# A change to a kernel

A Trainium2 kernel in Tile for eight cores. Each change is traced through the code before it is run; then its result is given, and at the end why.

## The inputs

From the reference program:

~~~python
D_MODEL = 1024
BATCH = 1
SEQ = 512
DEPTH = 1
CHUNK = 64
EPS = 1e-6
HG_HEADS = 8
HG_DK = 128
HG_DV = D_MODEL // HG_HEADS
HG_WIDTH_K = HG_HEADS * HG_DK
HG_WIDTH_V = HG_HEADS * HG_DV
GDN_QK_HEADS = 8
GDN_V_HEADS = 16
GDN_DK = 128
GDN_DV = 128
GDN_WIDTH_K = GDN_QK_HEADS * GDN_DK
GDN_WIDTH_V = GDN_V_HEADS * GDN_DV
CONV_K = 4
D_FF = 2816
IN_SIZES = (HG_WIDTH_K, HG_WIDTH_K, HG_WIDTH_V, HG_WIDTH_V,
            GDN_WIDTH_K, GDN_WIDTH_K, GDN_WIDTH_V, GDN_V_HEADS, GDN_V_HEADS, GDN_WIDTH_V,
            D_MODEL, D_MODEL)
IN_WIDTH = sum(IN_SIZES)
kernel_name = "hgrn2_gdn_gated_macaron_block"
_drawn_inputs = setup_float32
def setup_float32(seed: int = 0) -> dict:
    key = jax.random.key(0)
    ks = jax.random.split(key, 20)
    f32 = jnp.float32
    L = DEPTH
    def dense(k, shape):
        return jax.random.normal(k, shape, f32) * shape[-2] ** -0.5
    def gain(k, shape):
        return 1.0 + 0.05 * jax.random.normal(k, shape, f32)
    A = jax.random.uniform(ks[8], (L, GDN_V_HEADS), f32, 1.0, 16.0)
    dt = jnp.exp(jax.random.uniform(ks[9], (L, GDN_V_HEADS), f32, math.log(1e-3), math.log(1e-1)))
    dt_bias = dt + jnp.log(-jnp.expm1(-dt))
    return {
        "x": jax.random.normal(ks[0], (BATCH, SEQ, D_MODEL), f32),
        "ffn1_norm": gain(ks[1], (L, D_MODEL)),
        "ffn1_w_in": dense(ks[2], (L, D_MODEL, 2 * D_FF)),
        "ffn1_w_out": dense(ks[3], (L, D_FF, D_MODEL)),
        "mix_norm": gain(ks[4], (L, D_MODEL)),
        "w_in": dense(ks[5], (L, D_MODEL, IN_WIDTH)),
        "hgrn_lb_logits": 0.5 * jax.random.normal(ks[6], (L + 1, HG_WIDTH_K), f32),
        "hgrn_out_norm": gain(ks[7], (L, HG_DV)),
        "gdn_conv_w": 0.5 * jax.random.normal(ks[10], (L, CONV_K, 2 * GDN_WIDTH_K + GDN_WIDTH_V), f32),
        "gdn_a_log": jnp.log(A),
        "gdn_dt_bias": dt_bias,
        "gdn_out_norm": gain(ks[11], (L, GDN_DV)),
        "w_branch_hgrn": dense(ks[12], (L, HG_WIDTH_V, D_MODEL)),
        "w_branch_gdn": dense(ks[13], (L, GDN_WIDTH_V, D_MODEL)),
        "w_out": dense(ks[14], (L, D_MODEL, D_MODEL)),
        "ffn2_norm": gain(ks[15], (L, D_MODEL)),
        "ffn2_w_in": dense(ks[16], (L, D_MODEL, 2 * D_FF)),
        "ffn2_w_out": dense(ks[17], (L, D_FF, D_MODEL)),
        "final_norm": gain(ks[18], (D_MODEL,)),
    }
def setup_float32(seed=0):
    import zlib
    import numpy as np
    out = dict(_drawn_inputs(seed))
    spreads = {}
    factors = {'hgrn_lb_logits': 3.155, 'hgrn_out_norm': 3.602, 'gdn_out_norm': 3.592, 'ffn2_norm': 3.122}
    for name, (base, spread) in spreads.items():
        noise = np.random.default_rng([zlib.crc32(name.encode()), seed]).standard_normal(out[name].shape)
        drawn = base * np.exp(spread * noise) if base else spread * noise
        out[name] = __import__('jax').numpy.asarray(drawn.astype(out[name].dtype))
    for name, factor in factors.items():
        out[name] = (out[name] * factor).astype(out[name].dtype)
    return out
def setup_inputs():
    return {k: jnp.asarray(v).astype(jnp.bfloat16) for k, v in setup_float32(0).items()}
~~~

## The kernel

This version passes the check below. Parts that the changes do not touch are left out, as marked.

~~~python
import numpy as np
import ml_dtypes
from concourse import mybir, bass
F32 = mybir.dt.float32
BF = mybir.dt.bfloat16
AF = mybir.ActivationFunctionType
OP = mybir.AluOpType
AX = ("core_a", "core_b", "hbm")
G8 = [list(range(8))]
HALF = 256
NL = 7
OFF = dict(hq=0, hf=1024, hi=2048, hg=3072, gq=4096, gk=5120, gv=6144, ga=8192, gb=8208, gz=8224,
# ... lines 13 to 25 left out
def _consts():
    i = np.arange(128)
    P, T = np.meshgrid(i, i, indexing="ij")
    cols = {}
    cols["ident"] = (P == T).astype(np.float32)
    cols["ones"] = np.ones((128, 128), np.float32)
    mall = np.zeros((128, 8, 128), np.float32)
    hmask = np.zeros((128, 8, 128), np.float32)
    gmask = np.zeros((128, 7, 64), np.float32)
    for l in range(7):
        m = 1 << l
        mid = (T // (2 * m)) * 2 * m + m
        right = (T % (2 * m)) >= m
        mall[:, l] = np.where(right, (P >= mid) & (P <= T), (P > T) & (P < mid))
        pr = (P % (2 * m)) >= m
        same = (P // (2 * m)) == (T // (2 * m))
        hmask[:, l] = same & right & ~pr
        gmask[:, l] = -hmask[:, l][:, (i % (2 * m)) >= m]
    mall[:, 7] = P <= T
    hmask[:, 7] = P == T
    cols["mall"] = mall.reshape(128, -1)
# ... lines 47 to 57 stand in the diff
        o += v.shape[1]
    return np.concatenate(list(cols.values()), 1).astype(ml_dtypes.bfloat16), off
class Ev:
    def __init__(self):
        self.t = None
class Sched:
# ... lines 64 to 69 left out
    def spawn(self, gen, prio=0, t=0.0):
        self.n += 1
        st = dict(g=gen, prio=prio, t=t, join=0.0, eng=None, n=self.n)
        self.live.append(st)
# ... lines 74 to 86 left out
        ev.t = self.dma + 1.3
    def est(self, st):
# ... lines 89 to 91 left out
        if r == "J":
            return max(st["t"], st["join"])
        eng, dur, acq, rel, par = r
# ... lines 95 to 103 left out
    def run(self):
        while self.live:
# ... lines 106 to 124 left out
            eng, dur, acq, rel, par = st["req"]
# ... lines 126 to 129 left out
            for a in rel:
                self.slots[a].append(end + 0.15)
            if par:
# ... lines 133 to 137 left out
def S(eng, dur, acq=(), rel=(), par=False):
    return (eng, dur, (acq,) if isinstance(acq, str) else acq, (rel,) if isinstance(rel, str) else rel, par)
def pe(n, cols):
    return n * max(cols, 64) * 0.0005
def dv(n, x=1):
    return 0.07 + n / 960 / x
def ac(n):
    return 0.1 + n / 1200
def kernel(tc, ins, outs):
# ... lines 147 to 151 left out
    with tc.sbuf_pool(name="per", bufs=1) as per, \
            tc.sbuf_pool(name="wk", bufs=2) as wk, \
            tc.psum_pool(name="ps", bufs=1) as ps:
        def P(shape, dt, name):
            return per.tile(shape, dt, name=name)
        def W(shape, dt, name, bufs=2):
# ... lines 158 to 164 stand in the diff
        PE = nc.tensor
        PL = nc.gpsimd
        HB = HALF + 4
# ... lines 168 to 174 left out
        class Seg:
            def __init__(self, k, t0, n):
                self.k, self.t0, self.n, self.nb, self.b0 = k, t0, n, n // 128, t0 // 128
                self.sl = slice(t0, t0 + n)
                h, nb = t0 // HALF, self.nb
                off = (t0 % HALF) // 128
# ... lines 181 to 185 left out
        halves = [Seg(h, h * HALF, HALF) for h in range(2)]
        segs = [Seg(0, 0, 256), Seg(1, 256, 128), Seg(2, 384, 128)]
        allr = [rbig[:]] + [t[:] for t in rx + ryf]
        with tc.collective(replica_groups=G8, shared_outs=allr, sems=NSEM) as cc:
# ... lines 190 to 197 left out
            def cdma(depth=3, **kw):
# ... lines 199 to 203 left out
                chain.append(i)
# ... lines 205 to 210 left out
            C = P([128, carr.shape[1]], BF, "C")
            dma(out=C[:, 0:256], in_=cdram[:, 0:256])
            def cst(k):
                o, n = coff[k]
                return C[:, o:o + n]
            ident = cst("ident")
            ones = cst("ones")
# ... lines 218 to 276 left out
            def rsq(dst, src, mult, add, n):
                PL.tensor_scalar(out=dst, in0=src, scalar1=mult, scalar2=add, op0=OP.mult, op1=OP.add)
                PL.tensor_tensor(out=dst, in0=dst, in1=mhalf[:, 0:n], op=OP.pow)
# ... lines 280 to 285 left out
            nea = P([128, 2], F32, "nea")
            dtb = bcs[:, 258:260]
            s2 = P([128, 4, 512], BF, "s2")
            xss = P([128, 4], F32, "xss")
            xrs = P([128, 4], F32, "xrs")
            u1 = [P([128, 8, HALF], BF, f"u1{h}") for h in range(2)]
# ... lines 292 to 304 left out
            xoT = P([128, 512], BF, "xoT")
# ... lines 306 to 310 left out
            vh = P([128, 4, 128], BF, "vh")
            hfm = P([128, 4, 128], F32, "hfm")
            gab = P([128, 4, 4], F32, "gab")
            Sh = P([128, 128], BF, "Sh")
            Sg = P([128, 2, 128], BF, "Sg")
# ... lines 316 to 324 stand in the diff
            qkb = P([128, 2], F32, "qkb")
            bv = xt[:, 0, :].rearrange("p (b h t) -> p b h t", b=4, h=2)
            kend = xt[:, 1, :].rearrange("p (b h t) -> p b h t", b=4, h=2)
            qe = xt[:, 2, :].rearrange("p (b h t) -> p b h t", b=4, h=2)
            QKL = xt[:, 3, :].rearrange("p (b h t) -> p b h t", b=4, h=2)
            wTt = u1[1][:, 0:4, :].rearrange("p b (h t) -> p b h t", h=2)
            Ufin = u1[1][:, 4:8, :].rearrange("p b (h t) -> p b h t", h=2)
# ... lines 332 to 338 stand in the diff
            PL.memset(qkb[:, 1:2], 4e-6)
            PL.memset(zb[:], 0.0)
            V.memset(hbig[96:128, :], 0.0)
# ... lines 342 to 351 stand in the diff
            def fire(*k):
# ... lines 353 to 360 stand in the diff
                        t = max(min(sched.slots[k]), sched.now()) + 0.15 * i
                        if best is None or t < best[0]:
                            best = (t, k)
                return best[1] if best else "mx"
            def cp(eng, out, src, scale=None):
                if eng == "ACT":
                    act(out, src, AF.Copy, scale=1.0 if scale is None else scale)
                elif scale is None:
                    V.tensor_copy(out=out, in_=src)
                else:
                    V.tensor_scalar(out=out, in0=src, scalar1=scale, scalar2=None, op0=OP.mult)
            def hslice(h):
                return slice(h * HALF, (h + 1) * HALF)
            def g_gcol():
                yield S("PE", 0.1, "mx")
                pt = MX([128, 32], "ptn", BF)
                PE.transpose(pt[:, 0:8], rows[0:8, :], ident[0:8, 0:8])
                yield S("DVE", 0.1, (), "mx")
                V.tensor_copy(out=gcol1[:], in_=pt[:, 0:8])
            def g_small():
                yield S("PE", 0.1, "mx")
                pt2 = MX([128, 32], "ptn2", BF)
                PE.transpose(pt2[:, 0:28], rows[:, :], ident[0:28, 0:28])
# ... lines 384 to 386 left out
                fire("vc")
                yield S("PE", 0.2, "mx")
                pb = MX([128, 262], "pbc")
                PE.matmul(pb[:, 0:260], lhsT=ones[0:1, :], rhs=rv[:, 0:260], start=True, stop=True)
                gn = rv[:, 260:388].rearrange("o (v j) -> o j v", j=2)
                for j in range(2):
                    for i in range(2):
                        PE.matmul(pb[64 * i:64 * i + 64, 260 + j:261 + j], lhsT=gn[:, j, :], rhs=ones[0:1, 0:1],
                                  start=True, stop=True, skip_group_check=True)
                yield S("DVE", 0.8, (), "mx")
                V.tensor_copy(out=bcs[:], in_=pb[:, 0:260])
                V.tensor_scalar(out=gnc[:, 1:3], in0=pb[:, 260:262], scalar1=0.5, scalar2=None, op0=OP.mult)
                V.tensor_sub(lbB[:], bcs[:, 128:256], bcs[:, 0:128])
                yield S("ACT", 0.4)
                act(lbB[:], lbB[:], AF.Exp)
                act(nea[:], bcs[:, 256:258], AF.Exp)
# ... lines 403 to 405 left out
                V.tensor_scalar(out=nea[:], in0=nea[:], scalar1=-1.0, scalar2=None, op0=OP.mult)
                fire("small")
            def g_diag():
                yield ev("vc")
                for tl in range(4):
                    for j in range(4):
                        yield S("ACT", 0.3)
                        c = 12 + tl * 4 + j
                        act(diag[:, tl, j, :], ident, AF.Copy, scale=vc[:, c:c + 1])
                fire("diag")
            def g_xown():
                yield S("PE", 0.3, "mx")
                p = MX([128, 512], "pxo", BF)
                for b in range(4):
                    PE.transpose(p[:, b * 128:(b + 1) * 128], xo[:, b, :], ident)
                yield S("DVE", 0.35, (), "mx")
                V.tensor_copy(out=xoT[:], in_=p[:])
            def g_xprep(h):
                s = slice(2 * h, 2 * h + 2)
                xs = s2[:].rearrange("p (i a) b -> p i (a b)", i=2)
                b = 2 * h
                yield S("ACT", 1.05, par=True)
                junk = W([128, 8, 128], BF, "E")
                act(junk[:].rearrange("p a b -> p (a b)"), xt[:, b, :], AF.Square, accum_out=xss[:, b:b + 1])
                yield S("DVE", 1.15, par=True)
                junk = W([128, 8, 128], BF, "E")
                V.tensor_tensor_reduce(out=junk[:].rearrange("p a b -> p (a b)"), in0=xt[:, b + 1, :],
                                       in1=xt[:, b + 1, :], op0=OP.mult, op1=OP.add, scale=1.0, scalar=0.0,
                                       accum_out=xss[:, b + 1:b + 2])
                yield "J"
                yield S("POOL", 0.85)
                rsq(xrs[:, s], xss[:, s], 1.0 / 1024, 1e-6, 2)
                yield S("DVE", 0.75)
                for i in range(2):
                    V.tensor_scalar(out=xs[:, i, :], in0=xt[:, b + i, :], scalar1=xrs[:, b + i:b + i + 1],
                                    scalar2=None, op0=OP.mult)
                for k2 in range(2):
                    yield S("PE", 0.85, "mx")
                    p = MX([128, 4, HALF], "pxt", BF)
                    for kk in range(4):
                        k = k2 * 4 + kk
                        for i in range(2):
                            PE.transpose(p[:, kk, i * 128:(i + 1) * 128], xs[:, i, k * 128:(k + 1) * 128], ident)
                    if k2 == 0:
                        yield S("DVE", 1.1, (), "mx", par=True)
                        for kk in range(4):
                            V.tensor_scalar(out=u1[h][:, kk, :], in0=p[:, kk, :], scalar1=gcol1[:, kk:kk + 1],
                                            scalar2=None, op0=OP.mult)
                    else:
                        yield S("ACT", 1.4, (), "mx", par=True)
                        for kk in range(4, 8):
                            act(u1[h][:, kk, :], p[:, kk - 4, :], AF.Copy, scale=gcol1[:, kk:kk + 1])
                yield "J"
                fire("u1", h)
            def wcols(Wt, k, base, m):
# ... lines 461 to 463 left out
            def g_act(g, m, pa, pb, key, rs):
                pm = 128 if m < 2 else 96
                n = g.n
                if rs is not None:
                    yield ev("rs", 2, g.k)
                    yield S("DVE", dv(n), ("ft", "st"), "mm")
# ... lines 470 to 474 left out
                yield S("ACT", ac(n), "ft" if rs is None else ())
                t = W([128, HALF], F32, "ft")
                act(t[0:pm, 0:n], a, AF.Tanh, scale=0.5)
                yield S("DVE", dv(n), (), "mm" if rs is None else "st")
                s = W([128, HALF], BF, "fs")
                V.scalar_tensor_tensor(out=s[0:pm, 0:n], in0=t[0:pm, 0:n], scalar=1.0, in1=a, op0=OP.add, op1=OP.mult)
                if rs is not None:
                    yield S("DVE", dv(n, 2))
                    V.tensor_mul(s[0:pm, 0:n], s[0:pm, 0:n], rs[0][0:pm, 0:n])
                yield ev(key, "pb", g.k, m)
                yield S("DVE", dv(n), (), ("mx", "ft"))
                V.tensor_mul(g.hid[m][0:pm, :], s[0:pm, 0:n], pb[0][0:pm, 0:n])
                if m in g.sends:
                    yield S("POOL", 0.1)
                    src, dst, ms, us = g.sends[m]
                    bcast(dst, src, "R p f -> S p R f")
                    e = Ev()
                    sched.exchange(e, us)
                    for q in ms:
                        ev(key, "hid", g.k, q).t = e.t
            def g_ffn_in(g, u, Wt, key, uev, rs=None):
                yield uev
                n = g.n
                for m in range(3):
                    pm = 128 if m < 2 else 96
                    for k in range(8):
                        if k % 4 == 0:
                            yield S("PE", pe(4, n), () if k else "mm")
                        if k == 0:
                            pa = MM("pa")
                        PE.matmul(pa[0:pm, 0:n], lhsT=wcols(Wt, k, 0, m), rhs=u(k), start=k == 0, stop=k == 7)
                    pb = []
                    sched.spawn(g_act(g, m, pa, pb, key, rs), sched.cur["prio"] - 1, sched.now() + 0.15)
                    for k in range(8):
                        if k % 4 == 0:
                            yield S("PE", pe(4, n), () if k else "mx")
                        if k == 0:
                            pb.append(MX([128, 512], "pb"))
                        PE.matmul(pb[0][0:pm, 0:n], lhsT=wcols(Wt, k, 352, m), rhs=u(k), start=k == 0, stop=k == 7)
                    ev(key, "pb", g.k, m).t = sched.now() + 0.15
                fire(key, "indone", g.k)
            def g_ffn_out(g, key, box):
                c = 0
                for m in range(3):
                    pm = 128 if m < 2 else 96
                    yield ev(key, "hid", g.k, m)
                    yield S("PE", pe(8, g.n), "mm" if m == 0 else ())
                    if m == 0:
                        box.append(MM("po"))
# ... lines 524 to 527 left out
            def g_send(g, gc, key):
                hs = h1[:, g.sl]
                n, nb = g.n, g.nb
                yield S("ACT", ac(n), par=True)
                sq = W([128, HALF], BF, "sq")
                act(sq[:, 0:n], hs, AF.Square)
                yield S("DVE", dv(n, 2))
                hb = W([128, HB], BF, "hb")
                V.tensor_scalar(out=hb[:, 0:n], in0=hs, scalar1=vc[:, gc:gc + 1], scalar2=None, op0=OP.mult)
                yield "J"
                yield S("PE", 0.06, "mx")
                p = MX([128, 2], "pss")
                for i in range(nb):
                    PE.matmul(p[:, i:i + 1], lhsT=sq[:, i * 128:(i + 1) * 128], rhs=ones[:, 0:1],
# ... lines 542 to 547 left out
                sched.exchange(ev("x", key, g.k), 1.48)
            def g_rs(g, key, box, keep=None):
# ... lines 550 to 556 left out
                PL.tensor_tensor(out=ss[:, 0:nb], in0=ss[:, 0:nb], in1=mhalf[:, 0:nb], op=OP.pow)
                if keep:
                    PL.tensor_scalar(out=keep[2][:], in0=ss[:], scalar1=0.5, scalar2=None, op0=OP.mult)
                    fire("ss", key, g.k)
                yield S("DVE", 0.1 + 0.14 * nb)
                dg = W([128, 2, 128], BF, "dg")
                V.tensor_mul(dg[:, 0:nb, :], ident.unsqueeze(1).broadcast_to([128, nb, 128]),
                             ss[:, 0:nb].unsqueeze(2).broadcast_to([128, nb, 128]))
                yield S("PE", 0.12, "mx")
                p = MX([128, HALF], "prs")
                PE.matmul(p[:, 0:n], lhsT=ones, rhs=dg[:, 0:nb, :].rearrange("p a b -> p (a b)"), start=True, stop=True)
                yield S("ACT", ac(n), (), "mx")
                rb = keep[1] if keep else W([128, HALF], BF, "rb", 4)
                act(rb[:, 0:n], p[:, 0:n], AF.Copy)
                box.append(rb)
                fire("rs", key, g.k)
            kept = [(P([128, 2], F32, f"ks{h}"), P([128, HALF], BF, f"kb{h}"), P([128, 2], F32, f"kh{h}"))
                    for h in range(2)]
            def g_f1out(h):
                box = []
                g = halves[h]
                yield ev("f1", "indone", 1)
                yield from g_ffn_out(g, "f1", box)
                yield ev("vc")
                yield S("DVE", dv(HALF), (), "mm")
                i = V.scalar_tensor_tensor(out=h1[:, g.sl], in0=box[0][:, 0:HALF], scalar=0.25, in1=xoT[:, g.sl],
                                           op0=OP.mult, op1=OP.add)
                gate.append(i)
                fire("f1out", h)
                yield from g_send(g, 8, 1)
            gate = []
            def g_reload():
# ... lines 589 to 592 left out
                for n, a in enumerate(late):
# ... lines 594 to 599 left out
                    if n == 4:
                        ev("wb").t = sched.now() + 8.5
                load_win(W2, ins["ffn2_w_in"], cdma)
                load_wout("ffn2_w_out")
            def fm_mm(h, col):
                p = MM("pf")
                for k in range(8):
                    PE.matmul(p[:, 0:HALF], lhsT=Wm[:, k, col:col + 128], rhs=halves[h].rx[:, k, 0:HALF], start=k == 0,
                              stop=k == 7)
                return p[:, 0:HALF]
            def g_silu(out, p, n, rel, done=None, scale=0.5):
                yield S("ACT", ac(n), "st")
                t = W([128, 512], F32, "st", 2)
                act(t[:, 0:n], p, AF.Tanh, scale=scale)
                yield S("DVE", dv(n), (), (rel, "st"))
                V.scalar_tensor_tensor(out=out, in0=t[:, 0:n], scalar=1.0, in1=p, op0=OP.add, op1=OP.mult)
                if done:
                    fire(*done)
            def g_projt(h):
                yield ev("x", 1, h)
                for i in range(2):
                    b = 2 * h + i
                    yield S("PE", pe(8, 260), "mm")
# ... lines 623 to 661 left out
            def g_projb(h):
# ... lines 663 to 675 left out
                for j, n in enumerate(("gh", "gg")):
                    p = None
                    for q in range(2):
                        yield S("PE", pe(4, HALF), "mm" if q == 0 else ())
                        if q == 0:
                            p = MM("pf")
                        for k in range(4 * q, 4 * q + 4):
                            PE.matmul(p[:, 0:HALF], lhsT=Wm[:, k, wcol[n]:wcol[n] + 128],
                                      rhs=halves[h].rx[:, k, 0:HALF], start=k == 0, stop=k == 7)
                    sched.spawn(g_gate(h, j, p), 6, sched.now())
            def g_gate(h, j, p):
                yield S("DVE", 0.34, (), "mm")
                V.tensor_mul(tg[:, j, hslice(h)], p[:, 0:HALF], kept[h][1][:])
                yield S("ACT", 0.32)
                act(tg[:, j, hslice(h)], tg[:, j, hslice(h)], AF.Tanh, scale=0.5)
                fire("tg", h, j)
            def g_prep():
                yield ev("pt", 0)
                yield ev("pt", 1)
# ... lines 695 to 698 left out
                V.tensor_tensor(out=z[:], in0=gab[:, :, 0:2], in1=dtb.unsqueeze(1).broadcast_to([128, 4, 2]), op=OP.add)
# ... lines 700 to 703 left out
                act(a[:], a[:], AF.Exp, scale=-1.0)
                act(beta[:], gab[:, :, 2:4], AF.Tanh, scale=0.5)
                act(ea[:], hfm[:].rearrange("p a b -> p (a b)"), AF.Exp, scale=-1.0)
                yield S("ACT", 1.4, par=True)
                act(a[:], a[:], AF.Ln, bias=1.0)
                yield S("DVE", 0.75)
                V.tensor_mul(eb[:].rearrange("p (a b) -> p a b", a=4), ea[:].rearrange("p (a b) -> p a b", a=4),
                             lbB[:].unsqueeze(1).broadcast_to([128, 4, 128]))
                V.tensor_scalar(out=beta[:], in0=beta[:], scalar1=0.5, scalar2=0.5, op0=OP.mult, op1=OP.add)
                V.tensor_scalar(out=hbeta[:], in0=beta[:], scalar1=0.5, scalar2=None, op0=OP.mult)
                yield "J"
                yield S("ACT", 0.55)
# ... lines 716 to 722 stand in the diff
                yield S("DVE", 0.6, (), ("st", "st"))
                V.tensor_sub(lf[:].rearrange("p a b -> p (a b)"), eb[:], ea[:])
                yield S("ACT", 1.9)
                act(hfm[:], lf[:], AF.Exp)
# ... lines 727 to 729 left out
                p = MX([128, 4, 128], "pkt", BF)
                for i in range(4):
                    PE.transpose(p[:, i, :], kh[:, i, :], ident)
                yield S("ACT", 0.5, (), "mx")
                act(khT[:], p[:], AF.Copy)
                fire("kh")
            hst = {}
# ... lines 737 to 748 stand in the diff
                    yield S("ACT", 0.5, (), a, par=True)
                    act(Et[:, j * 4:(j + 1) * 4, :].rearrange("p a b -> p (a b)"), p[:], AF.Exp)
                yield S("PE", 0.06, "mx")
                p = MX([128, 128], "pK")
                PE.matmul(p[:], lhsT=msuf, rhs=lf[:, b, :], start=True, stop=True)
                yield S("ACT", 0.2, (), "mx")
                ke = W([128, 128], BF, "ke")
                act(ke[:], p[:], AF.Exp)
# ... lines 757 to 759 left out
                V.tensor_mul(QD[:], Et[:, 0:7, :], q.unsqueeze(1).broadcast_to([128, 7, 128]))
                yield S("DVE", 0.6)
                KD = W([128, 7, 128], BF, "KD")
# ... lines 763 to 769 stand in the diff
                        l = j * 4 + i
                        PE.matmul(p[:, i, :], lhsT=KD[:, l, :] if l < 7 else khT[:, b, :],
                                  rhs=QD[:, l, :] if l < 7 else q, start=True, stop=True)
                    yield S("DVE", 0.6, (), a, par=True)
                    V.tensor_mul(SC[:, j * 4:(j + 1) * 4, :].rearrange("p a b -> p (a b)"),
                                 p[:].rearrange("p a b -> p (a b)"), hmask[:, j * 512:(j + 1) * 512])
                yield S("ACT", 0.1, par=True)
                e7 = W([128, 1], F32, "e7", 4)
                act(e7[:], Et[:, 7, 127:128], AF.Copy)
                for q2 in range(2):
                    yield S("POOL", 0.6, (), "hg" if q2 else ())
                    if q2:
                        Q7 = W([128, 128], BF, "Q7", 3)
                        PL.tensor_tensor(out=Q7[:], in0=Et[:, 7, :], in1=q, op=OP.mult)
                    else:
                        kd2 = W([128, 128], BF, "kd2", 3)
                        PL.tensor_tensor(out=kd2[:], in0=ke[:], in1=kh[:, b, :], op=OP.mult)
                yield "J"
                hst[b] = (SC, kd2, Q7, e7)
                fire("sc", b)
# ... lines 790 to 802 stand in the diff
                    junk = W([128, 128], BF, "fj")
                    act(junk[:], s2[:, b, j * 128:(j + 1) * 128], AF.Square, scale=128 ** 0.5 if j == 0 else 1.0,
                        accum_out=ss[:, j:j + 1])
                yield S("POOL", 0.95)
                PL.tensor_tensor(out=ss[:], in0=ss[:], in1=qkb[:], op=OP.add)
                PL.tensor_tensor(out=ss[:], in0=ss[:], in1=mhalf[:, 0:2], op=OP.pow)
                e = freer()
                yield S(e, 0.34 if e == "DVE" else 0.56)
                cp(e, kq[:, b, 128:256], s2[:, b, 0:128], ss[:, 0:1])
                cp(e, kq[:, b, 0:128], s2[:, b, 128:256], ss[:, 1:2])
                yield S("PE", 0.15, "mx")
                pt = MX([128, 256], "pqk", BF)
                for j in range(2):
                    PE.transpose(pt[:, j * 128:(j + 1) * 128], kq[:, b, j * 128:(j + 1) * 128], ident)
                e = freer()
                yield S(e, 0.33, (), "mx")
                cp(e, kqT[:, b, :], pt[:])
                fire("kqT", b)
            gst = {}
# ... lines 822 to 830 stand in the diff
                PE.matmul(pc[:, 0:2], lhsT=tri, rhs=gg_[:, b, :], start=True, stop=True)
                PE.matmul(pc[:, 2:4], lhsT=msuf, rhs=gg_[:, b, :], start=True, stop=True)
# ... lines 833 to 865 stand in the diff
                yield S("PE", 0.12, "mx")
                pk = MX([128, 256], "pKK")
                PE.matmul(pk[:], lhsT=kqT[:, b, 0:128], rhs=kqT[:, b, :], start=True, stop=True)
                yield "J"
                yield S("DVE", 0.45)
                A = W([128, 2, 128], BF, "A", 4)
                for hh in range(2):
                    V.scalar_tensor_tensor(out=A[:, hh, :], in0=pk[:, 0:128], scalar=beta[:, b, hh:hh + 1],
                                           in1=L1[:, hh, :], op0=OP.mult, op1=OP.mult)
                kbe = W([128, 2, 128], BF, "kbe", 4)
                gst[b] = (A, kbe)
                fire("A", b)
                yield S("DVE", 0.35, (), "mx")
                V.tensor_mul(QKL[:, b], pk[:, 128:256].unsqueeze(1).broadcast_to([128, 2, 128]), L2[:])
# ... lines 880 to 883 left out
                gst[b] = (A, kbe)
                e = freer()
                yield S(e, 0.4 if e == "DVE" else 0.7)
                for hh in range(2):
                    cp(e, kbe[:, hh, :], kq[:, b, 0:128], nbe[:, hh:hh + 1])
                fire("kbe", b)
                sched.spawn(g_side(b, eB, ec), 5.5, sched.now())
            def g_side(b, eB, ec):
# ... lines 892 to 898 stand in the diff
                    PL.tensor_scalar(out=bv[:, b, hh, :], in0=s2[:, b, 256 + hh * 128:384 + hh * 128],
                                     scalar1=hbeta[:, b, hh:hh + 1], scalar2=None, op0=OP.mult)
                    yield S("POOL", 0.58)
                    PL.tensor_scalar(out=kend[:, b, hh, :], in0=kq[:, b, 0:128], scalar1=ec[:, 2 + hh:3 + hh],
                                     scalar2=None, op0=OP.mult)
                fire("bv", b)
            def hv(ap, m, right):
                return ap.rearrange("p (c r j) -> p c r j", r=2, j=m)[:, :, 1 if right else 0, :]
            def g_inv(b):
                yield ev("A", b)
# ... lines 909 to 968 stand in the diff
                    pw = MX([128, 2, 128], "pw")
                    for hh in range(2):
                        PE.matmul(pw[:, hh, :], lhsT=kbe[:, hh, :], rhs=U[:, hh, :], start=True, stop=True)
                    e = freer()
                    yield S(e, 0.33, (), "mx")
                    cp(e, wTt[:, b], pw[:])
                fire("inv", b)
            def g_out(b):
                yield ev("inv", b)
                yield ev("sc", b)
# ... lines 979 to 981 left out
                SC, kd2, Q7, e7 = hst[b]
                yield S("PE", pe(4, 128), "mx")
                pv = MX([128, 2, 128], "pvn")
# ... lines 985 to 987 left out
                        PE.matmul(pv[:, hh, :], lhsT=wTt[:, b, hh, :], rhs=Sg[:, hh, :], start=False, stop=True)
                e = freer()
# ... lines 990 to 1006 stand in the diff
                    yield S("PE", pe(2, 128), "mx")
                    pS = MX([128, 2, 128], "pSg")
                    for hh in range(2):
                        PE.matmul(pS[:, hh, :], lhsT=kend[:, b, hh, :], rhs=vn[:, hh, :], start=True, stop=True)
                    yield S("DVE", 0.42, (), "mx", par=True)
# ... lines 1012 to 1018 left out
                for hh in range(2):
                    PE.matmul(po[:, 1 + hh, :], lhsT=QKL[:, b, hh, :], rhs=vn[:, hh, :], start=False, stop=True,
                              skip_group_check=True)
                sched.spawn(g_fin(b, po), 1, sched.now() + 0.15)
                if b < 3:
                    yield S("PE", pe(1, 128), "mx")
                    pS = MX([128, 128], "pSh")
                    PE.matmul(pS[:], lhsT=kd2[:], rhs=vh[:, b, :], start=True, stop=True)
                    yield S("DVE", 0.25, (), ("mx", "sc"), par=True)
                    if b == 0:
                        V.tensor_copy(out=Sh[:], in_=pS[:])
                    else:
                        V.scalar_tensor_tensor(out=Sh[:], in0=Sh[:], scalar=e7[:], in1=pS[:], op0=OP.mult, op1=OP.add)
                    yield "J"
                fire("st", b)
            def g_fin(b, po):
                h, i = b // 2, b % 2
                yield ev("G2", b)
                yield S("ACT", 0.8, "fin")
                ss = W([128, 3], F32, "fss", 2)
                for m in range(3):
                    junk = W([128, 128], BF, "fj")
                    act(junk[:], po[:, m, :], AF.Square, scale=128 ** -0.5, accum_out=ss[:, m:m + 1])
                yield S("POOL", 1.05, par=True)
                PL.tensor_tensor(out=ss[:], in0=ss[:], in1=epsr[:], op=OP.add)
                PL.tensor_tensor(out=ss[:], in0=ss[:], in1=mhalf[:, 0:3], op=OP.pow)
                PL.tensor_scalar(out=ss[:], in0=ss[:], scalar1=kept[h][0][:, i:i + 1], scalar2=None, op0=OP.mult)
# ... lines 1046 to 1073 left out
            def g_tail(g):
# ... lines 1075 to 1130 left out
                pt = MX([128, 2, 128], "pft", BF)
# ... lines 1132 to 1192 left out
~~~

## The check

Each version is built for the chip and then run in the instruction-level simulator with its race detector on. The run must end, and the outputs must be finite and agree with the reference within bounds. A version can fail by a data race, a semaphore race, a deadlock, NaN or inf, wrong values, a read of memory that it has not written, or a refusal by the build. The simulator fills memory that was never written with NaN and refuses most reads of bytes that still belong to an earlier tile. Tile gives a tile its slot at its first write; tiles of one tag take their slots in the order in which the code first writes them, while other ready work may be reordered; a deadlock over slots is found when the kernel is built.

## Change 1, to the kernel above

~~~diff
--- before.py
+++ after.py
@@ -47,11 +47,7 @@
     cols["hmask"] = hmask.reshape(128, -1)
     cols["gmask"] = gmask.reshape(128, -1)
     cols["msuf"] = (P > T).astype(np.float32)
-    cols["ntri"] = -(P <= T).astype(np.float32)
-    neg_s = np.where(P > T, 0.0, -1e9)
-    neg_t = np.where(P <= T, 0.0, -1e9)
-    cols["negs"] = neg_s
-    cols["negt"] = neg_t
+    cols["negt"] = np.where(P <= T, 0.0, -1e9)
     off, o = {}, 0
     for k, v in cols.items():
         off[k] = (o, v.shape[1])
@@ -158,7 +154,7 @@
             return wk.tile(shape, dt, name=name, tag=name, bufs=bufs)
         def MM(name="mm"):
             return ps.tile([128, 512], F32, name=name, tag="mm", bufs=2)
-        def MX(shape, name="mx", dt=F32, tag="mx", bufs=4):
+        def MX(shape, name="mx", dt=F32, tag="mx", bufs=3):
             return ps.tile(shape, dt, name=name, tag=tag, bufs=bufs)
         act = nc.scalar.activation
         V = nc.vector
@@ -316,9 +312,9 @@
             kh = P([128, 4, 128], BF, "kh")
             khT = P([128, 4, 128], BF, "khT")
             gg_ = P([128, 4, 2], BF, "gg_")
+            ggf = P([128, 4, 2], F32, "ggf")
             beta = P([128, 4, 2], F32, "beta")
             hbeta = P([128, 4, 2], F32, "hbeta")
-            zero = P([128, 128], BF, "zero")
             epsr = P([128, 3], F32, "epsr")
             kq = u1[0][:, 0:4, :]
             kqT = u1[0][:, 4:8, :]
@@ -332,7 +328,6 @@
             gend = P([128, 4, 2], F32, "gend")
             zb = P([128, 2, NL, 2, 128], BF, "zb")
             PL.memset(xc[:, :, 0:3], 0.0)
-            PL.memset(zero[:], 0.0)
             PL.memset(epsr[:, 0:1], 512e-6)
             PL.memset(epsr[:, 1:3], 1e-6)
             PL.memset(qkb[:, 0:1], 512e-6)
@@ -342,10 +337,9 @@
             mall = cst("mall")
             msuf = cst("msuf")
             tri = mall[:, 7 * 128:8 * 128]
-            ntri = cst("ntri")
             hmask = cst("hmask")
             gm3 = cst("gmask").rearrange("p (l t) -> p l t", l=7)
-            sched = Sched(dict(mm=2, mx=4, po=2, st=2, ft=2, pre=4, hg=2, fin=2, sc=3))
+            sched = Sched(dict(mm=2, mx=3, po=1, iv=2, st=2, ft=2, pre=4, hg=2, fin=2, sc=3))
             E = {}
             def ev(*k):
                 return E.setdefault(k, Ev())
@@ -353,8 +347,8 @@
                 ev(*k).t = sched.now()
             def freer():
                 return "ACT" if sched.free.get("ACT", 0) <= sched.free.get("DVE", 0) + 0.1 else "DVE"
-            NB = dict(mx=4, po=2, mm=2)
-            def anyslot(order=("mx", "po", "mm")):
+            NB = dict(mx=3, po=1, mm=2, iv=2)
+            def anyslot(order=("mx", "po", "iv", "mm")):
                 best = None
                 for i, k in enumerate(order):
                     if sched.slots[k]:
@@ -716,7 +710,8 @@
                 act(ea[:], ea[:], AF.Ln, bias=1.0)
                 yield S("DVE", 0.2, par=True)
                 V.scalar_tensor_tensor(out=z[:], in0=z[:], scalar=0.0, in1=a[:], op0=OP.max, op1=OP.add)
-                V.tensor_mul(gg_[:], z[:], nea[:].unsqueeze(1).broadcast_to([128, 4, 2]))
+                V.tensor_mul(ggf[:], z[:], nea[:].unsqueeze(1).broadcast_to([128, 4, 2]))
+                V.tensor_copy(out=gg_[:], in_=ggf[:])
                 fire("gg")
                 yield S("ACT", 0.55)
                 act(eb[:], eb[:], AF.Ln, bias=1.0)
@@ -737,12 +732,12 @@
             def g_hgrn(b):
                 yield ev("kh")
                 yield ev("qT", b // 2)
-                a = anyslot(("po", "mx", "mm"))
+                a = anyslot(("po", "mx", "iv", "mm"))
                 yield S("PE", 0.25, ("hg", "sc", a))
                 Et = W([128, 8, 128], BF, "E")
                 for j in range(2):
                     if j:
-                        a = anyslot(("po", "mx", "mm"))
+                        a = anyslot(("po", "mx", "iv", "mm"))
                         yield S("PE", 0.25, a)
                     p = MX([128, 512], "pE", tag=a, bufs=NB[a])
                     PE.matmul(p[:], lhsT=lf[:, b, :], rhs=mall[:, j * 512:(j + 1) * 512], start=True, stop=True)
@@ -763,7 +758,7 @@
                 V.tensor_mul(KD[:], Et[:, 0:7, :], khT[:, b, :].unsqueeze(1).broadcast_to([128, 7, 128]))
                 SC = W([128, 8, 128], BF, "SC", 3)
                 for j in range(2):
-                    a = anyslot(("po", "mx", "mm"))
+                    a = anyslot(("po", "mx", "iv", "mm"))
                     yield S("PE", 0.25, a)
                     p = MX([128, 4, 128], "pS", tag=a, bufs=NB[a])
                     for i in range(4):
@@ -790,13 +785,14 @@
             def g_gdn(b):
                 yield ev("xc", b // 2)
                 yield ev("diag")
-                yield S("PE", pe(16, 128), "po")
-                p = MX([128, 512], "pcv", tag="po", bufs=2)
+                a = anyslot(("po", "iv", "mx", "mm"))
+                yield S("PE", pe(16, 128), a)
+                p = MX([128, 512], "pcv", tag=a, bufs=NB[a])
                 for tl in range(4):
                     for j in range(4):
                         PE.matmul(p[:, tl * 128:(tl + 1) * 128], lhsT=xc[:, tl, b * 128 + j:b * 128 + j + 128],
                                   rhs=diag[:, tl, j, :], start=j == 0, stop=j == 3)
-                yield from g_silu(s2[:, b, :], p[:], 512, "po")
+                yield from g_silu(s2[:, b, :], p[:], 512, a)
                 yield S("ACT", 0.6)
                 ss = W([128, 2], F32, "css", 4)
                 for j in range(2):
@@ -822,9 +818,14 @@
             def g_pre(b):
                 yield ev("gg")
                 e = freer()
-                yield S(e, 0.25, "pre")
+                yield S(e, 0.35 if e == "DVE" else 0.45, "pre")
                 gb = W([128, 2, 128], BF, "gb", 4)
-                cp(e, gb[:], gg_[:, b, :].unsqueeze(2).broadcast_to([128, 2, 128]))
+                if e == "DVE":
+                    V.tensor_mul(gb[:], tri.unsqueeze(1).broadcast_to([128, 2, 128]),
+                                 gg_[:, b, :].unsqueeze(2).broadcast_to([128, 2, 128]))
+                else:
+                    for hh in range(2):
+                        act(gb[:, hh, :], tri, AF.Copy, scale=ggf[:, b, hh:hh + 1])
                 gbf = gb[:].rearrange("p a b -> p (a b)")
                 yield S("PE", 0.06, "mx")
                 pc = MX([128, 4], "pgc")
@@ -833,33 +834,23 @@
                 yield S("ACT", 0.1, (), "mx", par=True)
                 ec = W([128, 4], F32, "ec", 4)
                 act(ec[:], pc[:], AF.Exp)
-                yield S("PE", 0.4, "mx")
-                p1 = MX([128, 2, 128], "pX1")
-                p1f = p1[:].rearrange("p a b -> p (a b)")
-                PE.matmul(p1[:], lhsT=ident, rhs=cst("negs").unsqueeze(1).broadcast_to([128, 2, 128]), start=True,
-                          stop=False, skip_group_check=True)
-                PE.matmul(p1f, lhsT=tri, rhs=gbf, start=False, stop=False, skip_group_check=True)
+                a = anyslot()
+                yield S("PE", 0.25, a)
+                p1 = MX([128, 4, 128], "pX1", tag=a, bufs=NB[a])
                 for hh in range(2):
-                    PE.matmul(p1[:, hh, :], lhsT=gb[:, hh, :], rhs=ntri, start=False, stop=True, skip_group_check=True)
-                yield S("ACT", 0.3, (), "mx", par=True)
-                L1 = W([128, 2, 128], BF, "L1", 4)
-                act(L1[:], p1[:], AF.Exp)
-                yield S("PE", 0.12, "mx")
-                p3 = MX([128, 2, 128], "pX3")
-                for hh in range(2):
-                    PE.matmul(p3[:, hh, :], lhsT=gb[:, hh, :], rhs=tri, start=True, stop=True)
-                yield S("ACT", 0.3, (), "mx", par=True)
-                eB = W([128, 2, 128], BF, "eB", 4)
-                act(eB[:], p3[:], AF.Exp)
-                yield S("PE", 0.4, "mx")
-                p2 = MX([128, 2, 128], "pX2")
-                p2f = p2[:].rearrange("p a b -> p (a b)")
+                    PE.matmul(p1[:, hh, :], lhsT=gb[:, hh, :], rhs=msuf, start=True, stop=True)
+                PE.matmul(p1[:, 2:4, :].rearrange("p a b -> p (a b)"), lhsT=ones, rhs=gbf, start=True, stop=True)
+                yield S("ACT", 0.53, (), a, par=True)
+                LE = W([128, 4, 128], BF, "LE", 4)
+                act(LE[:], p1[:], AF.Exp)
+                L1, eB = LE[:, 0:2, :], LE[:, 2:4, :]
+                a = anyslot()
+                yield S("PE", 0.25, a)
+                p2 = MX([128, 2, 128], "pX2", tag=a, bufs=NB[a])
                 PE.matmul(p2[:], lhsT=ident, rhs=cst("negt").unsqueeze(1).broadcast_to([128, 2, 128]), start=True,
-                          stop=False, skip_group_check=True)
-                PE.matmul(p2f, lhsT=ntri, rhs=gbf, start=False, stop=False, skip_group_check=True)
-                for hh in range(2):
-                    PE.matmul(p2[:, hh, :], lhsT=gb[:, hh, :], rhs=tri, start=False, stop=True, skip_group_check=True)
-                yield S("ACT", 0.3, (), "mx", par=True)
+                          stop=False)
+                PE.matmul(p2[:].rearrange("p a b -> p (a b)"), lhsT=msuf, rhs=gbf, start=False, stop=True)
+                yield S("ACT", 0.3, (), a, par=True)
                 L2 = W([128, 2, 128], BF, "L2", 4)
                 act(L2[:], p2[:], AF.Exp)
                 yield ev("kqT", b)
@@ -892,7 +883,7 @@
                 yield S("ACT", 0.1)
                 act(gend[:, b, :], eB[:, :, 127], AF.Copy)
                 yield S("POOL", 0.62, (), "pre")
-                PL.tensor_tensor(out=qe[:, b], in0=eB[:], in1=kqT[:, b, 128:256].unsqueeze(1).broadcast_to(
+                PL.tensor_tensor(out=qe[:, b], in0=eB, in1=kqT[:, b, 128:256].unsqueeze(1).broadcast_to(
                     [128, 2, 128]), op=OP.mult)
                 for hh in range(2):
                     yield S("POOL", 0.58)
@@ -909,60 +900,51 @@
                 A, kbe = gst[b]
                 T = W([128, 2, 128], BF, "T", 4)
                 U = Ufin[:, b]
+                i2 = ident.unsqueeze(1).broadcast_to([128, 2, 128])
                 for l in range(NL):
                     m = 1 << l
                     Z = zb[:, b % 2, l]
-                    a = anyslot()
+                    Up, Tp = (i2, i2) if l == 0 else (U, T[:])
+                    a = anyslot(("mx", "po", "mm"))
                     yield S("PE", pe(2, 64), a)
                     pz = MX([128, 2, 64], "pZ", tag=a, bufs=NB[a])
                     for hh in range(2):
-                        PE.matmul(pz[:, hh, :], lhsT=A[:, hh, :], rhs=hv(ident if l == 0 else U[:, hh, :], m, True),
-                                  start=True, stop=True)
-                    yield S("DVE", dv(128), (), a)
+                        PE.matmul(pz[:, hh, :], lhsT=A[:, hh, :], rhs=hv(Up[:, hh, :], m, True), start=True, stop=True)
+                    yield S("DVE", dv(128), (), a, par=l == 0)
                     V.tensor_mul(Z.rearrange("p h (c r j) -> p h c r j", r=2, j=m)[:, :, :, 1, :],
                                  pz[:].rearrange("p h (c j) -> p h c j", j=m),
                                  gm3[:, l, :].rearrange("p (c j) -> p c j", j=m).unsqueeze(1).broadcast_to(
                                      [128, 2, 64 // m, m]))
-                    n = 128 if l == 0 else 64
-                    a = anyslot()
-                    yield S("PE", pe(4, n), a)
-                    pu = MX([128, 2, n], "pU", tag=a, bufs=NB[a])
+                    if l == 0:
+                        yield S("PE", pe(1, 512), "iv")
+                        pu = MX([128, 4, 128], "pU", tag="iv", bufs=2)
+                        PE.matmul(pu[:], lhsT=ident, rhs=ident.unsqueeze(1).broadcast_to([128, 4, 128]), start=True,
+                                  stop=False, skip_group_check=True)
+                        yield "J"
+                    last = l == NL - 1
+                    yield S("PE", pe(2 if last else 4, 64))
                     for hh in range(2):
-                        if l == 0:
-                            PE.matmul(pu[:, hh, :], lhsT=ident, rhs=ident, start=True, stop=False)
-                            PE.matmul(pu[:, hh, :], lhsT=ident, rhs=Z[:, hh, :], start=False, stop=True)
-                        else:
-                            PE.matmul(pu[:, hh, :], lhsT=ident, rhs=hv(U[:, hh, :], m, True), start=True, stop=False)
-                            PE.matmul(pu[:, hh, :], lhsT=T[:, hh, :], rhs=hv(Z[:, hh, :], m, True), start=False,
-                                      stop=True)
+                        PE.matmul(hv(pu[:, hh, :], m, True), lhsT=Tp[:, hh, :], rhs=hv(Z[:, hh, :], m, True),
+                                  start=False, stop=True, skip_group_check=True)
+                    if not last:
+                        for hh in range(2):
+                            PE.matmul(hv(pu[:, 2 + hh, :], m, False), lhsT=Z[:, hh, :], rhs=hv(Tp[:, hh, :], m, False),
+                                      start=False, stop=True, skip_group_check=True)
                     e = freer()
-                    yield S(e, 0.1 + n / 550, (), a, par=True)
+                    n = 256 if l == 0 else 128
+                    yield S(e, 0.1 + n / 1000, (), "iv" if last else ())
                     if l == 0:
-                        cp(e, U, pu[:])
+                        cp(e, U, pu[:, 0:2, :])
                     else:
                         cp(e, U.rearrange("p h (c r j) -> p h c r j", r=2, j=m)[:, :, :, 1, :],
-                           pu[:].rearrange("p h (c j) -> p h c j", j=m))
-                    if l < NL - 1:
-                        a = anyslot()
-                        yield S("PE", pe(4, n), a)
-                        pt = MX([128, 2, n], "pT", tag=a, bufs=NB[a])
-                        for hh in range(2):
-                            if l == 0:
-                                PE.matmul(pt[:, hh, :], lhsT=ident, rhs=ident, start=True, stop=False)
-                                PE.matmul(pt[:, hh, :], lhsT=Z[:, hh, :], rhs=ident, start=False, stop=True)
-                            else:
-                                PE.matmul(pt[:, hh, :], lhsT=ident, rhs=hv(T[:, hh, :], m, False), start=True,
-                                          stop=False)
-                                PE.matmul(pt[:, hh, :], lhsT=Z[:, hh, :], rhs=hv(T[:, hh, :], m, False), start=False,
-                                          stop=True)
-                        e = freer()
-                        yield S(e, 0.1 + n / 550, (), a, par=True)
+                           pu[:, 0:2, :].rearrange("p h (c r j) -> p h c r j", r=2, j=m)[:, :, :, 1, :])
+                    if not last:
+                        yield S(e, 0.1 + n / 1000, par=True)
                         if l == 0:
-                            cp(e, T[:], pt[:])
+                            cp(e, T[:], pu[:, 2:4, :])
                         else:
                             cp(e, T[:].rearrange("p h (c r j) -> p h c r j", r=2, j=m)[:, :, :, 0, :],
-                               pt[:].rearrange("p h (c j) -> p h c j", j=m))
-                    yield "J"
+                               pu[:, 2:4, :].rearrange("p h (c r j) -> p h c r j", r=2, j=m)[:, :, :, 0, :])
                 yield ev("kbe", b)
                 if b > 0:
                     yield S("PE", pe(2, 128), "mx")
@@ -990,17 +972,15 @@
                 yield S(e, dv(256), (), "mx", par=True)
                 vn = W([128, 2, 128], BF, "vn")
                 cp(e, vn[:], pv[:])
-                yield S("PE", 0.16 + pe(11, 128), "po")
-                po = MX([128, 3, 128], "po", tag="po", bufs=2)
-                PE.matmul(po[:].rearrange("p a b -> p (a b)"), lhsT=zero[:], rhs=C[:, 0:384], start=True, stop=True,
-                          skip_group_check=True)
+                yield S("PE", pe(11, 128), "po")
+                po = MX([128, 3, 128], "po", tag="po", bufs=1)
                 if b > 0:
-                    PE.matmul(po[:, 0, :], lhsT=Q7[:], rhs=Sh[:], start=False, stop=True, skip_group_check=True)
+                    PE.matmul(po[:, 0, :], lhsT=Q7[:], rhs=Sh[:], start=True, stop=True, skip_group_check=True)
                     for hh in range(2):
                         PE.matmul(po[:, 1 + hh, :], lhsT=qe[:, b, hh, :], rhs=Sg[:, hh, :], start=False, stop=True,
                                   skip_group_check=True)
                 for l in range(8):
-                    PE.matmul(po[:, 0, :], lhsT=SC[:, l, :], rhs=vh[:, b, :], start=False, stop=True,
+                    PE.matmul(po[:, 0, :], lhsT=SC[:, l, :], rhs=vh[:, b, :], start=b == 0 and l == 0, stop=True,
                               skip_group_check=True)
                 yield "J"
                 if b < 3:
~~~

### Trace

1. The hunks, in order.
 - Constants: `ntri` and `negs` go, `negt` stays, so later columns shift through `coff`.
 - `MX` default bufs goes 4 to 3.
 - `ggf` (fp32, [128,4,2]) is new. `zero`, its memset and the `ntri` name go.
 - `Sched` and `NB`: mx 3, po 1, mm 2, iv 2. `anyslot` gains "iv".
 - `g_prep` writes `ggf`, then copies it into `gg_`.
 - `g_hgrn` and `g_gdn` take slots by `anyslot`.
 - `g_pre`: `gb` becomes tri times g, with `LE` and `p1` of [128,4,128] and a new `p2`.
 - `g_side` uses `eB` as a view.
 - `g_inv` keeps one `pu` in an "iv" bank over seven levels.
 - `g_out` drops the clearing matmul of `po`.

2. PSUM space. Each tile is at most 512 fp32, which is one 2 KiB bank. Before: mm 2 + mx 4 + po 2 = 8. After: 2 + 3 + 1 + 2 = 8. The printed tags with bufs agree: `pU` has bufs=2 on "iv", `po` has bufs=1, and the calls with `tag=a` take `NB[a]`. Space holds.

3. New names. `ggf` is written by `V.tensor_mul(ggf[:], ...)` before `fire("gg")`, and `g_pre` begins with `yield ev("gg")`, so the write is emitted before `scale=ggf[:, b, hh:hh+1]` reads it. That scale is a [128,1] fp32 SBUF pointer, which ScalarE takes. Printed uses of `zero`, `ntri` and `negs` all vanish with their definitions.

4. `g_pre` decay sums. With gb[p,i] = g[p] for p<=i, `lhsT=gb[:, hh, :], rhs=msuf` gives out[i,j] = sum of g over j<p<=i. The old sum was the same for i>j, with -1e9 elsewhere. For i=5, j=2 it is g3+g4+g5 both ways. For i=2, j=5 the old exp was 0, while the new sum is empty and the exp is 1. Does `A` then carry a wrong upper triangle into the inverse?

5. Testing that. `pz` = A^T times the right columns of U, then multiplied by `gm3`, which is nonzero only for left rows and right columns of one 2m block. At level l, U is block-diagonal with blocks of m. Level 0, column 1: U has support at row 1, so row 0 uses A[1,0], strictly lower. Level 3 (m=8), column 12: support is rows 8 to 12, the surviving rows are 0 to 7, and the entries A[8..12, 0..7] are strictly lower. Level 6: rows 64 to 127 against 0 to 63, lower again. The ones above the diagonal are finite and multiplied by zero. The printed lines use `A` nowhere else, so the missing mask costs nothing.

6. The other two sums. `ones` against `gbf` gives the sum over p<=t on every partition, as the old `eB` had. `lhsT=msuf, rhs=gbf` gives the sum over i<p<=t, and `negt` blocks i>t, so `L2` agrees too. In `p1` each matmul starts and stops alone, so a later start clearing the bank's bits loses no partial sum. In `p2` both matmuls cover the same 256 columns, start then accumulate. `LE` at 4 slots of 1 KiB replaces `L1` and `eB` at 4 of 512 B each. Its last printed reader is under `g_side`, whose "pre" release has the same depth, 4.

7. `g_inv`, level 0. `pu[:]` is started by ident against ident four times, 512 columns, so every bit of the bank is set. U right columns then add T^T Z, and T left columns add Z^T T, both with start=False, so the bank accumulates. `i2[:, hh, :]` is ident itself. `Z` is full width with its left columns zero from the `zb` memset, since only right columns are ever written.

8. A middle and the last level. At l=3, PE reads SBUF `T` and `Z` and adds onto columns 8 to 15, 24 to 31 and so on of the U half; the old code formed ident times U plus the same product. Both products use the old `T`, because its copy comes after. The copies move right columns of U and left columns of T, the only ones changed. At l=6 no T is formed, and "iv" is released at the step that emits the U copy. Do the copies collide with PE in the same bank? Each copy is emitted after both matmul groups and before the next level's; Tile serializes two engines on one bank within a tile, so the order holds.

9. `po` without clearing. The Trainium skill's PSUM page says a first matmul clears the bits of the whole bank, and a later one without the flag overwrites where the bit is clear. For b=0: SC level 0 starts, levels 1 to 7 add, and `QKL` writes columns 128 to 383 by overwriting, one matmul per column range. For b=1 to 3: `Q7` starts, `qe` overwrites, then SC and `QKL` add. All outputs span 128 partitions, so every quadrant is cleared. Could a `qe` matmul move ahead of `Q7`, having disjoint columns? Tile gives two TensorE instructions on one bank queue order, and that keeps the start first.

10. Slots with mx=3. In the second FFN, `g_act` waits for `ev("rs", 2, g.k)` while `pb` holds mx, and `prs` needs mx. Can three `pb` tiles fill it? Each `pb` follows a `pa` on "mm", and mm has 2, released only after rs. At most two `pb` wait, leaving one mx for `prs`.

11. Slots po and iv. The `po` tile of `g_out` waits for `g_fin`, which waits on G2 from the projections. An iv holder in `g_inv` asks only mx, po or mm, never a second iv, and waits for `kbe` after releasing iv. `g_gdn` holds its slot over `g_silu`'s "st", which frees itself at its DVE step. Since a release is recorded as its last reader is emitted, tile order follows. Users of po in left-out lines cannot be judged.

12. Operands. The `cp` views are p, h, c, j, with the destination pattern as before. PE output stepping by 2m lies inside one bank in fp32. The moving operand of 512 columns is within the limit.

13. Weighing. No fault remains on the printed lines. The riskiest new access is the unflagged write to `po[:, 1 + hh, :]`, closed by the start matmul ahead of it on the same bank; after it comes the tighter mx pool, closed by mm=2. The forecast is a pass, with residual risk in slot order and unseen lines.

Verdict before the run: it passes the check (chance of passing: 82 in 100).

### Result

The version read memory that it had not written, or went out of bounds.

~~~text
concourse.bass_interp.WorkerFailure: Worker process crashed during simulation: 1 (exit code 1), 2 (exit code 1), 4 (exit code 1), 6 (exit code 1), 7 (exit code 1), 8 (exit code 1)
Worker 1 raised RuntimeError: Attempt to read data for sbuf tensor xoT_172 (id: 36) accessed memory that's uninitialized
(The other workers' errors are in this exception's `raised`, and on stderr.)
~~~

## Trying a fix

Worker 1 reports a read of unwritten bytes of `xoT_172`. `xoT` is written by `V.tensor_copy(out=xoT[:], in_=p[:])` in `g_xown` and, in printed code, read only in `g_f1out`. The reader waits for `f1 indone` and `vc`, neither of which includes that copy, and `g_xown` fires nothing. Only the simulated schedule kept the write first. `g_xown` needs an "mx" slot; lowering that count from 4 to 3 in `Sched` likely delayed it past the reader. Of itself Tile does not order a read behind a write emitted later. A repair can supply that event, awaited before `g_ffn_out` takes its "mm" slot. Restoring a fourth mx bank would exceed eight with the two iv banks. The same slip leaves `gcol1` unguarded, and both `g_xprep` calls use one `xs`: half 1 could overwrite it before half 0 is transposed.

~~~diff
--- before.py
+++ after.py
@@ -372,4 +372,5 @@
                 yield S("DVE", 0.1, (), "mx")
                 V.tensor_copy(out=gcol1[:], in_=pt[:, 0:8])
+                fire("gcol")
             def g_small():
                 yield S("PE", 0.1, "mx")
@@ -415,4 +416,5 @@
                 yield S("DVE", 0.35, (), "mx")
                 V.tensor_copy(out=xoT[:], in_=p[:])
+                fire("xoT")
             def g_xprep(h):
                 s = slice(2 * h, 2 * h + 2)
@@ -430,8 +432,11 @@
                 yield S("POOL", 0.85)
                 rsq(xrs[:, s], xss[:, s], 1.0 / 1024, 1e-6, 2)
+                if h:
+                    yield ev("xs", 0)
                 yield S("DVE", 0.75)
                 for i in range(2):
                     V.tensor_scalar(out=xs[:, i, :], in0=xt[:, b + i, :], scalar1=xrs[:, b + i:b + i + 1],
                                     scalar2=None, op0=OP.mult)
+                yield ev("gcol")
                 for k2 in range(2):
                     yield S("PE", 0.85, "mx")
@@ -447,4 +452,5 @@
                                             scalar2=None, op0=OP.mult)
                     else:
+                        fire("xs", h)
                         yield S("ACT", 1.4, (), "mx", par=True)
                         for kk in range(4, 8):
@@ -570,4 +576,5 @@
                 box = []
                 g = halves[h]
+                yield ev("xoT")
                 yield ev("f1", "indone", 1)
                 yield from g_ffn_out(g, "f1", box)
~~~

Each reader of `xoT` and `gcol1` is now emitted after its writer, and the second use of `xs` after the transposes of the first. The waits hold no slot and no bank count changes. The new risk is a spawn order in left-out lines that makes one wait circular, or a changed schedule that exposes another unguarded read or a slot order Tile refuses. Numerical faults may also still be hidden, since the run stopped early. A pass is more likely than not. Chance of passing: 76 in 100.

The patched version passed the check.

The run confirms that the fault is gone and the new waits do not deadlock; the patched version was not run on a chip. The `xoT` event cures it. Its wait stands before `g_ffn_out`, so the matmuls of that generator too are emitted after a copy that only the later addition needs. That place is not a must: a wait next to `ev("vc")`, before the addition, would also emit the read after its write. No run tested the `gcol` and `xs` guards alone; whether the two `g_xprep` calls could interleave rests on left-out spawns.

## Why change 1 failed

The rule that decides the case is that Tile draws dependencies from the order in which the code emits accesses: a read emitted before its write gets no wait for it. It comes from Tile's tracking and the generators run by `Sched`. Before the change no printed line protected the read, only the emission order that the schedule happened to give; that scarcer mx slots overturned it is likely, not shown.

A chip would be harmed: nothing orders the read after the write, so `h1` would take whatever SBUF held (not run).

The trace in hindsight. No step visited `g_xown` or `g_f1out`. Step 10 came nearest: it took up "mx=3" and asked only "Can three `pb` tiles fill it?", a deadlock question. It left unasked whether fewer slots can change which generator is emitted first. Step 13 repeated this by closing the mx pool with "mm=2". Its claim "No fault remains on the printed lines" was false, since both ends of the unprotected read are printed.

Step 3 applied exactly the needed test to `ggf`, finding `fire("gg")` before the read; it was limited to new names, although a changed slot count re-times old ones.

The numbers recounted in steps 2, 6 and 8 hold: eight banks, 1 KiB for `LE`, columns 8 to 15 and 24 to 31. The arguments of steps 4 to 9 on the decay sums, `pu` and `po` fit the passing run, since the patched version keeps those lines. No second fault showed.

To carry over. Where a Python scheduler sets the emission order, a change of its slot counts calls for checking every read of a buffer filled by another generator: where nothing else keeps the write emitted before the read, an event fired after the write must be waited for before the read, even in lines the diff leaves alone.
